# A change to a kernel

A Trainium2 kernel in Tile. Each change is traced through the code before it is run; then its result is given, and at the end why.

## The inputs

From the reference program:

~~~python
D_MODEL = 2048
BATCH = 1
SEQ = 256
DEPTH = 2
N_A_LAYERS = DEPTH // 2
N_B_LAYERS = DEPTH - N_A_LAYERS
EPS = 1e-6
GLA_HEADS = 4
GLA_KEY_DIM = D_MODEL // 2
GLA_VAL_DIM = D_MODEL
GLA_HEAD_K = GLA_KEY_DIM // GLA_HEADS
GLA_HEAD_V = GLA_VAL_DIM // GLA_HEADS
GLA_GATE_RANK = 16
GLA_GATE_NORMALIZER = 16.0
GLA_CHUNK = 64
MOBA_HEADS = 16
MOBA_HEAD_DIM = D_MODEL // MOBA_HEADS
MOBA_BLOCK = 256
MOBA_TOPK = 3
MOBA_Q_CHUNK = 32
REL_BUCKETS = 32
REL_MAX_DISTANCE = 128
FFN_HIDDEN = ((8 * D_MODEL // 3 + 255) // 256) * 256
CONV_WIDTH = 3
kernel_name = "yoco_gla_moba_convffn_t5bias"
_drawn_inputs = setup_inputs
def setup_inputs(seed: int = 0) -> dict:
    key = jax.random.key(seed)
    ks = jax.random.split(key, 21)
    f32 = jnp.float32
    def nrm(k, shape, scale):
        return jax.random.normal(k, shape, f32) * scale
    def gain(k, shape):
        return 1.0 + 0.02 * jax.random.normal(k, shape, f32)
    D, KD, VD, R = D_MODEL, GLA_KEY_DIM, GLA_VAL_DIM, GLA_GATE_RANK
    HD = MOBA_HEADS * MOBA_HEAD_DIM
    F = FFN_HIDDEN
    return {
        "x": nrm(ks[0], (BATCH, SEQ, D), 1.0),
        "gla_norm": gain(ks[1], (N_A_LAYERS, D)),
        "gla_w_in": nrm(ks[2], (N_A_LAYERS, D, 2 * KD + 2 * VD), D ** -0.5),
        "gla_gk_w1": nrm(ks[3], (N_A_LAYERS, D, R), D ** -0.5),
        "gla_gk_w2": nrm(ks[4], (N_A_LAYERS, R, KD), R ** -0.5),
        "gla_gk_b": nrm(ks[5], (N_A_LAYERS, KD), 0.1),
        "gla_o_norm": gain(ks[6], (N_A_LAYERS, GLA_HEAD_V)),
        "gla_w_out": nrm(ks[7], (N_A_LAYERS, VD, D), VD ** -0.5),
        "kv_norm": gain(ks[8], (D,)),
        "kv_w": nrm(ks[9], (D, 2 * HD), D ** -0.5),
        "k_norm_w": gain(ks[10], (MOBA_HEAD_DIM,)),
        "moba_norm": gain(ks[11], (N_B_LAYERS, D)),
        "moba_w_q": nrm(ks[12], (N_B_LAYERS, D, HD), D ** -0.5),
        "moba_q_norm": gain(ks[13], (N_B_LAYERS, MOBA_HEAD_DIM)),
        "moba_w_out": nrm(ks[14], (N_B_LAYERS, HD, D), HD ** -0.5),
        "rel_bias": nrm(ks[15], (REL_BUCKETS, MOBA_HEADS), 0.2),
        "ffn_norm": gain(ks[16], (DEPTH, D)),
        "ffn_w_up": nrm(ks[17], (DEPTH, D, 2 * F), D ** -0.5),
        "ffn_conv_w": nrm(ks[18], (DEPTH, CONV_WIDTH, 2 * F), CONV_WIDTH ** -0.5),
        "ffn_conv_b": nrm(ks[19], (DEPTH, 2 * F), 0.02),
        "ffn_w_down": nrm(ks[20], (DEPTH, F, D), F ** -0.5),
    }
def setup_inputs(seed=0):
    import zlib
    import numpy as np
    out = dict(_drawn_inputs(seed))
    spreads = {}
    factors = {'gla_o_norm': 4.389,
     'kv_norm': 8.0,
     'k_norm_w': 8.0,
     'moba_norm': 8.0,
     'moba_q_norm': 8.0,
     'ffn_norm': 3.051,
     'ffn_conv_b': 3.02,
     'rel_bias': 3.101}
    for name, (base, spread) in spreads.items():
        noise = np.random.default_rng([zlib.crc32(name.encode()), seed]).standard_normal(out[name].shape)
        drawn = base * np.exp(spread * noise) if base else spread * noise
        out[name] = __import__('jax').numpy.asarray(drawn.astype(out[name].dtype))
    for name, factor in factors.items():
        out[name] = (out[name] * factor).astype(out[name].dtype)
    return out
~~~

## The kernel

This version passes the check below. Parts that the changes do not touch are left out, as marked.

~~~python
import math
from contextlib import ExitStack, nullcontext
import concourse.bass as bass
import concourse.tile as tile
from concourse import mybir
from concourse._compat import with_exitstack
F32 = mybir.dt.float32
F32R = mybir.dt.float32r
I32 = mybir.dt.int32
AF = mybir.ActivationFunctionType
OP = mybir.AluOpType
AX = mybir.AxisListType
PSUM = bass.MemoryType.PSUM
DRAM = bass.MemoryType.DRAM
D = 2048
S = 256
KT = D // 128
NP = KT // 2
KD = 1024
VD = 2048
GH = 4
HV = VD // GH
MH = 16
F = 5632
FT = F // 128
EPS = 1e-6
NEG = -3.0e38
C_GN, C_KVN, C_MN, C_FN, C_ON, C_KN, C_QN, C_CW = 0, 16, 32, 48, 80, 84, 85, 86
C_CB = C_CW + 2 * 3 * 2 * FT
NC_COLS = C_CB + 2 * 2 * FT
def _order(text):
    return [(int(k.rstrip("+^")), k[len(k.rstrip("+^")):]) for k in text.split()]
LAG = 8
UP_LAG = (8, 11)
EARLY = (1, 3)
ASIDE = (5, 7, 9, 11, 13, 15, 16)
MADE = {5: 0, 17: (1, 4), 7: 1, 9: 2, 11: 3, 19: (4, 4), 13: 5, 15: 6, 16: 7, 12: 9, 14: 11, 10: 8, 8: 10, 18: 6, 6: 4}
FIRST = "0 1+ 2 3+ 4 5+ 7+ 6 9+ 11+ 8 13+ 15+ 10 16+ 17+ 18 19+ 12+ 14+ 20 21"
ORDERS = [[_order(FIRST), _order("0 2 4 6 1+ 3+ 5+ 7+ 9+ 11+ 13+ 18 15^ 14+ 16+ 17^ 19+ 12^ 10+ 8^ 20 21")],
          [_order(FIRST), _order("0 1+ 3+ 5+ 2 7+ 9+ 11+ 4 13^ 15+ 16+ 17^ 6+ 18^ 19+ 12^ 14+ 10^ 8+ 20 21")]]
def _tail(order):
    return min(3, len(order) - 1 - max(i for i, (_, seven) in enumerate(order) if seven))
class WeightStream:
    AHEAD = 2
    def __init__(self, tc, raw, parts):
        self.tc, self.nc, self.raw, self.parts = tc, tc.nc, raw, parts
        self.halves = []
        self.tiles, self.split = {}, {}
        self.n_dma = self.n_split = 0
        self.cuts, self.lead = {}, {}
        self.loads, self.holds, self.row = [], {}, None
        self.slot, self.first, self.x_low = None, None, None
    def _half(self, src, deep, far, home=""):
        self.halves.append((src, deep, far, home))
    @staticmethod
    def rows(w, g, c0, n=2048):
        return w[g, 128 * c0:128 * (c0 + n)].rearrange("(p c) -> p c", p=128)
    def add(self, w, g, cols, deep):
        for c0 in range(0, cols, 2048):
            n = min(2048, cols - c0)
            rows = self.rows(w, g, c0, n)
            for o in range(0, n, 1024):
                self._half(rows[:, o:o + 1024], deep, 7)
    def add_quads(self, w, g, order, parked):
        for i, (_, seven) in enumerate(order):
            rows = self.rows(w, g, 2048 * i)
            if seven:
                self._half(rows[:, 512:1024], True, 10)
                self._half(rows[:, 1024:2048], True, 10)
                for o in (0, 1024):
                    self._half(parked[g, i][:, o:o + 1024], True, 10, seven)
            else:
                for o in (0, 1024):
                    self._half(rows[:, o:o + 1024], True, 10)
    def buffer(self, name="wraw"):
        return self.raw.tile([128, 1024], F32, name=name, tag="half")
    def start(self, engine, dst, src):
        n = len(self.loads)
        with self.tc.issue_after(self.row) if self.row and n < 32 else nullcontext():
            d = engine.dma_start(dst, src)
        self.loads.append(d.ins)
        if engine is self.nc.sync:
            self.row = d.ins
        if n in self.holds:
            self.behind(d, self.holds[n])
        return d
    def behind(self, d, n):
        self.tc.add_manual_dep(d.ins, self.loads[n].name,
                               mybir.DependencyInfo(mybir.DependencyClass.Sync, mybir.DependencyReason.DATA))
    def _dma(self, upto):
        while self.n_dma < min(upto, len(self.halves)):
            n = self.n_dma
            src, _, _, home = self.halves[n]
            width = src.shape[1]
            t = self.slot([128, 1024], F32, "sums") if home == "^" else self.buffer("ahead" if home else "wraw")
            for a, b in self.cuts.get(n, ((0, width),)):
                self.load = self.start(self.nc.sync, t[:, a:b], src[:, a:b])
                for job in self.lead.get((n, a), ()):
                    job()
            self.tiles[n] = t[:, :width]
            self.n_dma += 1
    def prefetch(self, i):
        nc = self.nc
        while self.n_split < len(self.halves):
            n = self.n_split
            _, deep, far, _ = self.halves[n]
            if n > i + self.AHEAD + deep:
                break
            self._dma(n + 1)
            src = self.tiles.pop(n)
            hi = self.parts.tile([128, 1024], F32R, name="whi")
            lo = self.parts.tile([128, 1024], F32R, name="wlo")
            for a, b in ((0, 512), (512, 1024)) if n < 4 else ((0, src.shape[1]),):
                with self.tc.issue_after(self.first) if n + a else nullcontext():
                    self.high = nc.scalar.copy(hi[:, a:b], src[:, a:b])
                with nullcontext() if n + a else self.tc.issue_after(self.x_low):
                    self.low = nc.vector.tensor_sub(lo[:, a:b], src[:, a:b], hi[:, a:b].bitcast(F32))
            self.split[n] = (hi, lo)
            self.n_split += 1
            self._dma(n + 1 + far)
    def get(self, i, less=0):
        self.prefetch(i - less)
        return self.split.pop(i)
@with_exitstack
def trunk(ctx: ExitStack, tc: tile.TileContext, xT, cst, msk, w1p, w2a, w_k, w_qa, w_v2, w_v, w_gt, w_got2, w_got,
          w_up02, w_up0, w_dn0, w_kk, w_kv, w_mq2, w_mq, w_mot, w_up12, w_up1, w_dn1, rel, onehot, out):
    nc = tc.nc
    V, A, T = nc.vector, nc.scalar, nc.tensor
    keep = ctx.enter_context(tc.tile_pool(name="keep", bufs=1))
    big = ctx.enter_context(tc.tile_pool(name="big", bufs=32))
    raw = ctx.enter_context(tc.tile_pool(name="raw", bufs=10))
    parts = ctx.enter_context(tc.tile_pool(name="parts", bufs=4))
    tmp = ctx.enter_context(tc.tile_pool(name="tmp", bufs=6))
    small = ctx.enter_context(tc.tile_pool(name="small", bufs=2))
    acc_ps = ctx.enter_context(tc.tile_pool(name="acc_ps", bufs=3, space=PSUM))
    mis_ps = ctx.enter_context(tc.tile_pool(name="mis_ps", bufs=2, space=PSUM))
    dram = ctx.enter_context(tc.tile_pool(name="dram", bufs=1, space=DRAM))
    def slot(shape, dt, name):
        return big.tile(shape, dt, name=name, tag="slot")
    def temp(name, shape=(128, 2, S), dt=F32):
        return tmp.tile(list(shape), dt, name=name, tag="temp")
    def bank(name, shape):
        return mis_ps.tile(list(shape), F32, name=name, tag="bank")
    ws = WeightStream(tc, raw, parts)
    ahead = [[(g, i) for g, order in enumerate(orders) for i, (_, seven) in enumerate(order) if seven]
             for orders in ORDERS]
    parked = []
    for layer, todo in enumerate(ahead):
        t = dram.tile([len(todo), 128, 2048], F32, name=f"tsum{layer}")
        parked.append({at: t[n] for n, at in enumerate(todo)})
    plan = [(w_v2, 1, 16384), (w_k, 2, 8192), (w_qa, 2, 8192), (w_v, 2, 8192), (w_gt, 4, 8192), (w_got2, 1, 16384), (w_got, 2, 8192),
            (w_up02, 1, 16384), (w_up0, FT // 2 - 2, 8192), (w_dn0, 2, None),
            (w_mq2, 1, 16384), (w_mq, 2, 8192), (w_kk, 4, 8192), (w_kv, 4, 8192), (w_mot, 4, 8192),
            (w_up12, 1, 16384), (w_up1, FT // 2 - 2, 8192), (w_dn1, 2, None)]
    for w, groups, cols in plan:
        for g in range(groups):
            if cols:
                ws.add(w, g, cols, False)
            else:
                layer = int(w is w_dn1)
                ws.add_quads(w, g, ORDERS[layer][g], parked[layer])
    ws.slot = slot
    hs = [slot([128, 2, 2, S], F32, f"h{p}") for p in range(NP // 2)]
    h = [hs[p // 2][:, p % 2] for p in range(NP)]
    cs = keep.tile([128, NC_COLS], F32, name="cs")
    mk = keep.tile([128, 256], F32, name="mk")
    ones = keep.tile([128, 128], F32R, name="ones")
    one = keep.tile([128, 1], F32, name="one")
    kqw = keep.tile([128, 1], F32, name="kqw")
    mhalf = keep.tile([128, 8], F32, name="mhalf")
    V.memset(ones.bitcast(F32), 1.0)
    idle = slot([128, 512], F32R, "idle")
    nc.gpsimd.memset(idle.bitcast(F32), 0.0)
    junk = bank("junk", (128, 512))
    for _ in range(10):
        T.matmul(junk, ones, idle, start=True, stop=True)
    V.memset(one, 1.0)
    gn = keep.tile([128, KT], F32, name="gn")
    V.memset(mhalf, -0.5)
    def load_x(p):
        for i in range(2) if p == 0 else (slice(0, 2),):
            ws.start(nc.sync if p else A, h[p][:, i], xT[p].rearrange("a (b c) -> a b c", b=2)[:, i])
# ... lines 183 to 188 left out
    def load_rest():
        ws.holds.update((len(ws.loads) + i, 12) for i in range(4))
        ws.start(nc.sync, w1f.rearrange("a b c -> a (b c)"), w1p)
        ws.start(nc.sync, w2s, w2a)
        ws.start(nc.sync, cs, cst)
        ws.start(nc.sync, mk, msk)
# ... lines 195 to 200 left out
    def col(c):
        return gn[:, c - C_GN:c - C_GN + 1] if C_GN <= c < C_GN + KT else cs[:, c:c + 1]
    def make_xw(p, c, name):
        x = slot([128, 2, 2 * S], F32R, name)
        for i in range(2):
            n = col(c + 2 * p + i)
            if ws.x_low:
                hi = A.activation(x[:, i, :S], h[p][:, i, :], AF.Copy, scale=n)
                ws.first = ws.first or hi.ins
            else:
                V.tensor_scalar(x[:, i, :S], h[p][:, i, :], n, None, op0=OP.mult)
            low = V.scalar_tensor_tensor(x[:, i, S:], h[p][:, i, :], n, x[:, i, :S].bitcast(F32),
                                         op0=OP.mult, op1=OP.subtract)
            ws.x_low = ws.x_low or low.ins
        return x
    def add_squares(p, acc):
        if p == 0:
            A.activation(acc, h[p], AF.Square)
        else:
            sq = temp("hsq")
            A.activation(sq, h[p], AF.Square)
            V.tensor_add(acc, acc, sq)
    def rsqrt(dst, src, scale, shape):
        m = temp("rs_m", shape)
        V.tensor_scalar(m, src, scale, EPS, op0=OP.mult, op1=OP.add)
        y = temp("rs_y", shape)
        A.activation(y, m, AF.Ln)
        A.activation(y, y, AF.Exp, scale=-0.5)
        u = temp("rs_u", shape)
        A.activation(u, y, AF.Square)
        V.tensor_mul(u, u, m)
        V.tensor_scalar(u, u, -0.5, 1.5, op0=OP.mult, op1=OP.add)
        V.tensor_mul(dst, y, u)
    def spread_sum(ps, sq):
        halves_ = temp("sum_parts", dt=F32R)
        split(halves_[:, 0], halves_[:, 1], sq)
        for i in range(2):
            T.matmul(ps, ones, halves_[:, i], start=i == 0, stop=i == 1)
    def token_rstd(acc, columns):
        ps = bank("sum_h", (128, S + 2))
        V.tensor_add(acc[:, 0], acc[:, 0], acc[:, 1])
        spread_sum(ps[:, :S], acc[:, 0])
        n = S + 2 if columns else S
        if columns:
            sum_columns(ps[:, S:], acc)
        r = small.tile([128, S + 2], F32, name="rstd_h")
        rsqrt(r[:, :n], ps[:, :n], 1.0 / D, (128, n))
        return r[:, :S], r[:, S:]
    def sum_columns(ps, acc):
        for t in range(2):
            T.matmul(ps[:, t:t + 1], acc[:, 0, 128 * t:128 * t + 128], one, start=True, stop=True)
    def column_rstd(acc):
        ps = bank("sum_h", (128, 2))
        V.tensor_add(acc[:, 0], acc[:, 0], acc[:, 1])
        sum_columns(ps, acc)
        m, r = (small.tile([128, 2], F32, name=n) for n in ("mean_h", "col_h"))
        V.tensor_scalar(m, ps, 1.0 / D, EPS, op0=OP.mult, op1=OP.add)
        nc.gpsimd.tensor_tensor(r, m, mhalf[:, :2], op=OP.pow)
        return r
    cur = [0]
    later = []
    def after(steps, job):
        later.append((cur[0] + steps, job))
    def make_ahead(layer, w, steps):
        def work(at):
# ... lines 266 to 269 left out
            src = ws.rows(w, at[0], 2048 * at[1])
            for t, o in zip(two, (0, 1024)):
                with tc.issue_after(ws.load.ins):
                    nc.sync.dma_start(t, src[:, o:o + 1024])
            def turn(job):
                with tc.issue_after(ws.low.ins):
                    job()
            def store():
                for t, o in zip(two, (0, 1024)):
                    nc.gpsimd.dma_start(parked[layer][at][:, o:o + 1024], t)
            for i, job in enumerate(jobs):
                after(5 + i, lambda job=job: turn(job))
            after(8, store)
        for i, at in zip(steps, ahead[layer], strict=True):
            after(i, lambda at=at: work(at))
    def after_high():
        return tc.issue_after(ws.high.ins)
    def after_low():
        return tc.issue_after(ws.low.ins)
    def step(less=0):
        due = [job for at, job in later if at <= cur[0]]
        later[:] = [(at, job) for at, job in later if at > cur[0]]
        for job in due:
            job()
        halves_ = ws.get(cur[0], less)
        cur[0] += 1
        return halves_
    def gemm_tok(xs, groups=1):
        out_ = [acc_ps.tile([128, 2, 512], F32, name="acc") for _ in range(groups)]
# ... lines 299 to 312 left out
    def square(y, x, spread=False):
        def row(m, copy):
            xs_ = x[32 * m:32 * m + 32].rearrange("a t (n c b) -> a n t c b", c=4, b=32)
            for c in range(4):
                copy(y[32 * c:32 * c + 32, :, :, 32 * m:32 * m + 32], xs_[:, :, :, c])
        def row_behind(m):
            with after_high():
                row(m, A.copy)
        for m in range(4):
            if spread:
                after(2 + m, lambda m=m: row_behind(m))
            else:
                row(m, nc.gpsimd.tensor_copy)
    def squares(name, xs):
        x, y = slot([128, 2, 512], F32, name + "T"), slot([128, 4, S], F32, name)
        for t in range(2):
            with after_low():
                V.transpose(x[:, t], xs[t])
        square(y.rearrange("p n (t s) -> p n t s", t=2), x, True)
        return y
    def rows(xs):
        return lambda kt: xs[kt // 2][:, kt % 2, :]
    def bc(r):
        return r[:, None, :S].to_broadcast([128, 2, S])
    def split(dst_hi, dst_lo, src):
        A.copy(dst_hi, src)
        V.tensor_sub(dst_lo, src, dst_hi.bitcast(F32))
    class Norm:
        def __init__(self, c, name, rows=True, columns=False):
            self.c, self.name, self.rows, self.columns, self.xs = c, name, rows, columns, {}
            self.acc = keep.tile([128, 2, S], F32, name="acc_sq", tag="acc_sq")
        def operand(self, p):
            self.xs[p] = make_xw(p, self.c, self.name)
        def feed(self, p):
            self.operand(p)
            add_squares(p, self.acc)
        def close(self):
            if self.rows:
                self.rstd, self.col = token_rstd(self.acc, self.columns)
            else:
                self.col = column_rstd(self.acc)
    make_ahead(0, w_dn0, [24 + 9 * i for i in range(len(ahead[0]))])
    nrm = Norm(C_GN, "xw", columns=True)
    for p in range(2):
        nrm.operand(p)
# ... lines 358 to 362 left out
    def first_squares(p):
        with tc.issue_after(ws.high.ins):
            add_squares(p, nrm.acc)
# ... lines 366 to 369 left out
    def v_out(v, ps, n):
        r0, r1 = (n.col[:, t:t + 1] for t in range(2))
        A.activation(v[0][:, 0, :], ps[:, 0, :], AF.Copy, scale=r0)
        V.scalar_tensor_tensor(v[0][:, 1, :], ps[:, 0, :], r0, v[0][:, 0, :].bitcast(F32),
                               op0=OP.mult, op1=OP.subtract)
        A.activation(v[1], ps[:, 1, :], AF.Copy, scale=r1)
    def mix(out_, v, n, ph, pl, p1):
        vh, vl = v[0][:, 0, n:n + 128], v[0][:, 1, n:n + 128]
        T.matmul(out_, vh, ph, start=True, stop=False)
        T.matmul(out_, vh, pl, start=False, stop=False)
        T.matmul(out_, vl, ph, start=False, stop=False)
        T.matmul(out_[:, 128:], v[1][:, n:n + 128], p1, start=False, stop=True)
    w1s = [slot([128, 8, 128], F32R, f"w1s{i}") for i in range(2)]
    w2t = slot([81, KD], F32R, "w2t")
    zst = slot([81, S], F32R, "zst")
    for t in w1s + [w2t, zst]:
        ws.behind(nc.gpsimd.memset(t.bitcast(F32), 0.0), -1)
    smask = slot([128, 2 * S], F32, "smask")
    nc.gpsimd.memset(smask, 1.0)
    nc.gpsimd.memset(smask.rearrange("p (c j) -> p c j", j=64)[:, :, 0:1], 0.0)
    zaug = slot([17, S], F32, "zaug")
    nc.gpsimd.memset(zaug, 1.0)
    la = [slot([128, 2, 2 * S], F32, f"la{i}") for i in range(2)]
    ng = [slot([128, 2, 2 * S], F32, f"ng{i}") for i in range(2)]
    bt = [slot([128, 2, 2 * S], F32, f"bcum{i}") for i in range(2)]
    bcum = [bt[hd // 2][:, hd % 2].rearrange("p (a b) -> p a b", a=2) for hd in range(GH)]
    def gate_rank():
        zps = bank("z", (128, 512))
        for kt in range(KT):
            T.matmul(zps, w1s[kt // 8][:, kt % 8, :], xs(kt), start=kt == 0, stop=kt == KT - 1)
        zt, zl = temp("zt", (16, S)), temp("zl", (16, S))
        A.copy(zt, zps[:16, S:])
        A.copy(zl, zps[32:48, :S])
        V.tensor_add(zt, zt, zl)
        V.tensor_add(zt, zt, zps[:16, :S])
        V.tensor_mul(zaug[:16, :], zt, nrm.rstd[:16, :S])
        A.copy(zst[0:17], zaug)
        A.copy(zst[32:49], zaug)
        V.tensor_sub(zst[64:81], zaug, zst[0:17].bitcast(F32))
    def gate_logits(hd):
        gp = bank("gk", (128, 2, S))
        for i in range(2):
            T.matmul(gp[:, i, :], w2t[:, (2 * hd + i) * 128:(2 * hd + i + 1) * 128], zst,
                     start=True, stop=True)
        gp = gp.rearrange("p a b -> p (a b)")
        A.activation(la[hd // 2][:, hd % 2], gp, AF.Abs)
        A.activation(ng[hd // 2][:, hd % 2], gp, AF.Relu, scale=-1.0 / 16.0)
    def gate_decay(i):
        A.activation(la[i], la[i], AF.Exp, scale=-1.0)
        A.activation(la[i], la[i], AF.Ln, bias=1.0)
        V.scalar_tensor_tensor(la[i], la[i], -1.0 / 16.0, ng[i], op0=OP.mult, op1=OP.subtract)
        for j in range(2):
            V.tensor_tensor_scan(bt[i][:, j], smask, la[i][:, j], 0.0, OP.mult, OP.add)
    def gate_split():
        for i in range(2):
            split(w1s[i][:, :, :16], w1s[i][:, :, 32:48], w1f[:, 8 * i:8 * i + 8, :])
        A.copy(w2t[0:17], w2s)
        A.copy(w2t[64:81], w2s)
        V.tensor_sub(w2t[32:49], w2s, w2t[0:17].bitcast(F32))
    after(12, gate_split)
# ... lines 430 to 436 left out
    def chunks(t):
        return t.rearrange("p a (c j) -> p a c j", j=64)
    def tiles(t):
        return t.rearrange("p a (c j) -> p a c j", j=128)
    kie, qq, dec = [], [], []
    def turned(ps, name, scale):
        us = [temp(name, (128, 512)) for _ in range(2)]
        for t in range(2):
            with after_high():
                A.activation(us[t], ps[:, t, :], AF.Copy, scale=scale[:, t:t + 1])
        return squares(name, us)
    def key(hd, k):
        b = bcum[hd]
        d = small.tile([128, 2, 4], F32, name="dec", bufs=4)
# ... lines 451 to 457 left out
        with after_low():
            V.tensor_mul(ke[:, :, :, 0, :], tiles(k), tiles(eb))
        A.copy(ke[:, :, :, 1, 64:], ke[:, :, :, 0, 64:])
        db = temp("db")
        V.tensor_sub(chunks(db), last.to_broadcast([128, 2, 4, 64]), chunks(b))
        A.activation(db, db, AF.Exp)
        V.tensor_mul(ke[:, :, :, 1, :64], tiles(k)[:, :, :, :64], tiles(db)[:, :, :, :64])
        V.tensor_mul(qk[:, :, 384:448], ke[:, :, 0, 1, :64], d[:, :, 1:2].to_broadcast([128, 2, 64]))
        V.tensor_mul(qk[:, :, 448:512], k[:, :, 64:128], db[:, :, 64:128])
        kie.append(ke)
        qq.append(qk)
        dec.append(d)
    def key_turn(g, ps):
        y = turned(ps, "k", nrm.col)
        for i in range(2):
            after(LAG + i, lambda i=i: key(2 * g + i, y[:, 2 * i:2 * i + 2]))
    for g in range(2):
        ps = gemm_tok(xs)
        after(0, lambda g=g, ps=ps: key_turn(g, ps))
# ... lines 477 to 495 left out
    def gla_values(hd):
# ... lines 497 to 499 left out
        for c in range(2):
            op = bank("oT", (128, 2, S))
            for i in range(2):
                n = (2 * c + i) * 128
                mix(op[:, i, :], v, n, attr[:, hd % 2, 0], attr[:, hd % 2, 1], at[:, 256:384])
            A.copy(o[:, 2 * c:2 * c + 2, :], op)
            A.activation(sq[:, 2 * c:2 * c + 2, :], op, AF.Square)
        V.tensor_add(sq[:, 0:2, :], sq[:, 0:2, :], sq[:, 2:4, :])
        V.tensor_add(sq[:, 0, :], sq[:, 0, :], sq[:, 1, :])
        heads[hd]["o"], heads[hd]["sq"] = o, sq
    def gla_norm(hd):
        sq = heads[hd].pop("sq")
        rp = bank("sum_o", (128, S))
        spread_sum(rp, sq[:, 0, :])
        r = rstd_o[:, hd, :]
        rsqrt(r, rp, 1.0 / HV, (128, S))
        heads[hd]["r"] = r
    def query(hd, q):
        eb = temp("eb")
        with after_high():
            A.activation(eb, bcum[hd], AF.Exp)
        qk = qq[hd]
        with after_low():
            V.tensor_mul(qk[:, :, :S], q, eb)
        A.copy(qk[:, :, 256:320], qk[:, :, 128:192])
        V.tensor_mul(qk[:, :, 320:384], qk[:, :, 192:256], dec[hd][:, :, 2:3].to_broadcast([128, 2, 64]))
        for lag, job in ((2, gla_scores), (9 if hd == 3 else 4, gla_values), (11 if hd == 3 else 6, gla_norm)):
            after(lag, lambda job=job, hd=hd: job(hd))
    qcol = small.tile([128, 2], F32, name="qcol", bufs=1)
    def query_turn(g, ps):
        if g == 0:
            V.tensor_scalar(qcol, nrm.col, 1.0 / 16.0, None, op0=OP.mult)
        y = turned(ps, "q", qcol)
        for i in range(2):
            after(LAG + i, lambda i=i: query(2 * g + i, y[:, 2 * i:2 * i + 2]))
    for g in range(2):
        ps = gemm_tok(xs)
        after(0, lambda g=g, ps=ps: query_turn(g, ps))
    for hd in (2, 3):
        ps = gemm_tok(xs)
        after(0, lambda hd=hd, ps=ps: v_out(vg[hd], ps, nrm))
    go = {}
    def gate_out(p, g):
        hd, c = p // 2, p % 2
        with after_low():
            V.tensor_mul(g, g, bc(heads[hd]["r"]))
        for i in range(2):
            V.scalar_tensor_tensor(g[:, i, :], heads[hd]["o"][:, 2 * c + i, :], col(C_ON + 2 * c + i),
                                   g[:, i, :], op0=OP.mult, op1=OP.mult)
        gx = slot([128, 2, 2 * S], F32R, "go")
        split(gx[:, :, :S], gx[:, :, S:], g)
        go[p] = gx
    def gate_turn(g, ps):
        us = [temp("g", (128, 512)) for _ in range(2)]
        for t in range(2):
            A.activation(us[t], ps[:, t, :], AF.Silu, scale=nrm.col[:, t:t + 1])
        y = squares("gate", us)
        for i in range(2):
            after(LAG + i, lambda i=i: gate_out(2 * g + i, y[:, 2 * i:2 * i + 2]))
    for g in range(4):
        ps = gemm_tok(xs)
        after(0, lambda g=g, ps=ps: gate_turn(g, ps))
    def project(xs, kts, norms, two):
        def join(p, y):
            with after_low():
                V.tensor_add(h[p], h[p], y)
            for n in norms:
                n.feed(p)
        def turn(g, ps):
            y = squares("out", [ps[:, t, :] for t in range(2)])
            for i in range(2):
                after(LAG + i, lambda i=i: join(2 * g + i, y[:, 2 * i:2 * i + 2]))
# ... lines 572 to 580 left out
    aside = dram.tile([2, len(ASIDE), 128, 768], F32R, name="aside")
    def room(k, hid_k, kept):
        n = len(combos)
        if n % 4 < 3:
            rooms.append(slot([128, 4, 2, 128], F32R, "comb"))
            combos[k] = [(rooms[-1][:, f, 0], rooms[-1][:, f, 1]) for f in range(3)]
        else:
            combos[k] = [(c[:, 3, 0], c[:, 3, 1]) for c in rooms[-3:]]
        combos[k].append((hid_k[:, 0, 128:S], hid_k[:, 0, S + 128:]) if kept else
                         (rooms[-1][:, 3, 0], rooms[-1][:, 3, 1]))
        return rooms[-1] if n % 4 < 3 else None
    def sums(halves_):
        (a0, a1), (b0, b1) = halves_
        t = temp("comb", (128, 4, 128))
        V.tensor_add(t[:, 0], a1, b1)
        V.tensor_sub(t[:, 1], t[:, 0], a0)
        V.tensor_sub(t[:, 2], a0, a1)
        V.tensor_sub(t[:, 3], b0, t[:, 1])
        return t
    def combine(k, hid_k, halves_, kept=True):
        own = room(k, hid_k, kept) if k not in combos else rooms_of[k]
        t = sums(halves_)
        if own is not None and not kept:
            return split(own[:, :, 0], own[:, :, 1], t)
        if own is not None:
            split(own[:, 0:3, 0], own[:, 0:3, 1], t[:, 0:3])
        else:
            for f in range(3):
                split(*combos[k][f], t[:, f])
        split(*combos[k][3], t[:, 3])
    def put_aside(layer, k, hid_k, halves_):
        t = sums(halves_)
        c = slot([128, 3, 2, 128], F32R, "aside")
        split(c[:, :, 0], c[:, :, 1], t[:, 0:3])
        nc.gpsimd.dma_start(aside[layer, ASIDE.index(k)], c.rearrange("a b c d -> a (b c d)"))
        split(hid_k[:, 0, 128:S], hid_k[:, 0, S + 128:], t[:, 3])
    def take_back(layer, k, hid_k):
        own = room(k, hid_k, True)
        nc.gpsimd.dma_start(own[:, 0:3].rearrange("a b c d -> a (b c d)"), aside[layer, ASIDE.index(k)])
    def combine_parts(k, hid, kept):
        t = temp("whole")
        with tc.issue_after(ws.low.ins):
            V.tensor_add(t, hid[k][:, :, :S], hid[k][:, :, S:])
        combine(k, hid[k], [(t[:, i, :128], t[:, i, 128:]) for i in range(2)], kept)
    def ffn(layer, nrm, then):
# ... lines 626 to 630 left out
        def turn_up(g, ps):
            x = slot([128, 2, 512], F32, "uT")
            us = [temp("up", (128, 512)) for _ in range(2)]
            for t in range(2):
                with after_high():
                    A.activation(us[t], ps[:, t, :], AF.Copy, scale=nrm.col[:, t:t + 1])
                with after_low():
                    V.transpose(x[:, t], us[t])
            y = slot([128, 2, 2, S], F32, "up")
            square(y.rearrange("p j i (t s) -> p (j i) t s", t=2), x, g < 19)
            for jj in range(2):
                after(UP_LAG[jj], lambda jj=jj: conv(g, jj, y[:, jj]))
# ... lines 643 to 658 left out
        def gate(g, jj, au):
            with after_high():
                A.activation(au[:, 0, :], au[:, 0, :], AF.Silu)
            with after_low():
                V.tensor_mul(au[:, 0, :], au[:, 0, :], au[:, 1, :])
            if jj == 0:
                hid.append(slot([128, 2, 2 * S], F32R, "hid"))
            split(hid[g][:, jj, :S], hid[g][:, jj, S:], au[:, 0, :])
            whole[jj] = (au[:, 0, :128], au[:, 0, 128:])
            if jj and (g in EARLY or g in ASIDE):
                two = [whole[0], whole[1]]
                after(1, lambda: combine(g, hid[g], two) if g in EARLY else put_aside(layer, g, hid[g], two))
# ... lines 671 to 677 left out
    def down(layer, hid, ready, jobs):
        sevens = [{k for k, seven in order if seven} for order in ORDERS[layer]]
        done = set(EARLY)
        for b, order in enumerate(ORDERS[layer]):
# ... lines 682 to 695 left out
            low = acc_ps.tile([128, 2, 512], F32, name="acc")
            p = {2: low[:, 0], 3: low[:, 1], 4: bank("p4", (128, 512)), 8: bank("p8", (128, 512))}
            left = dict.fromkeys(range(1, 9), 0)
            for k, seven in order:
# ... lines 700 to 702 left out
            def prods(*todo):
                w = step()
                for n, _, _ in todo:
                    if n not in p:
                        two = acc_ps.tile([128, 2, 512], F32, name="acc")
                        p.update({n: two[:, 0], {1: 6, 5: 7}[n]: two[:, 1]})
                for xi, wi in ((0, 0), (1, 0), (0, 1)):
                    for n, x, f in todo:
                        left[n] -= 1
                        T.matmul(p[n], x[xi], w[wi][:, 512 * f:512 * f + 512], start=n not in begun, stop=left[n] == 0)
                        begun.add(n)
            def part(k, i, t):
                x = hid[k][:, i, 128 * t:]
                return x[:, :128], x[:, S:S + 128]
            def comb(k, f):
                return combos[k][f]
# ... lines 719 to 742 left out
    def u_sums(p, r):
        u3 = temp("u3", (128, 512))
        if r is None:
            r = [temp(f"c{i}", (128, 512)) for i in (0, 1)] + [u3, temp("c3", (128, 512))]
            A.copy(r[0], p[1])
            V.tensor_add(r[1], r[0], p[6])
            V.tensor_add(u3, r[1], p[7])
# ... lines 750 to 752 left out
        u2 = temp("u2", (128, 512))
        A.copy(u2, p[1])
        V.tensor_add(r[0], r[0], p[1])
        V.tensor_add(u2, u2, p[6])
# ... lines 757 to 763 left out
    hscr = dram.tile([2, 128, D], F32, name="hscr")
    def turn_h(p):
        x = temp("hT", (128, 2, 8, 32))
        with tc.issue_after(ws.low.ins):
            V.transpose(x.rearrange("p i q b -> p (i q b)"), h[p].rearrange("p i s -> p (i s)"))
        to = hscr.rearrange("t (q a) d -> a (t q) d", a=32)
        for m in range(4):
            for i in range(2):
                c0 = 256 * p + 128 * i + 32 * m
                with tc.issue_after(ws.load.ins):
                    nc.sync.dma_start(to[:, :, c0:c0 + 32], x[32 * m:32 * m + 32, i])
    def last_down(hid):
        def ready(b, p):
            r = []
            for t in range(2):
                for c in range(2):
                    x = temp("res", (128, 512))
                    nc.gpsimd.dma_start(x, hscr[t, :, 1024 * b + 512 * c:1024 * b + 512 * c + 512])
                    r.append(x)
            u_sums(p, r)
            def end(c, ns):
                for t, n in enumerate(ns):
                    x = r[2 * t + c]
                    V.tensor_add(x, x, p[n])
                    c0 = 1024 * b + 512 * c
                    (A if n == 8 else nc.sync).dma_start(out[t, :, c0:c0 + 512], x)
            return end
        down(1, hid, ready, {})
    hspill = dram.tile([NP, 128, 2 * S], F32, name="hspill")
    def park(p):
        nc.gpsimd.dma_start(hspill[p], h[p].rearrange("a b c -> a (b c)"))
    def first_down(hid, nrm):
        rscr = dram.tile([4, 2, 2, 32, 4, 256], F32, name="rscr")
# ... lines 797 to 814 left out
        def store(q, xs):
            for f in range(2):
                for m in range(4):
                    with tc.issue_after(ws.load.ins):
                        nc.sync.dma_start(rscr[q // 2, f, :, :, m].rearrange("c b x -> b c x"),
                                          xs[f][32 * m:32 * m + 32].rearrange("b (c x) -> b c x", c=2))
        def fetch(q):
            sums_back[q] = y = temp("rsum", (128, 512))
            with tc.issue_after(ws.load.ins):
                nc.sync.dma_start(y.rearrange("p (m x) -> p m x", m=4),
                                  rscr[q // 2, :, :, :, :, 128 * (q % 2):128 * (q % 2) + 128]
                                  .rearrange("f c b m x -> (f c b) m x"))
        def back(q):
            x = h[q].rearrange("p i (t m a) -> p (i t) m a", t=2, a=32)
            V.tensor_add(x, x, sums_back[q].rearrange("p (m f a) -> p f m a", m=4, a=32))
        def load_back(m):
            hs[m] = slot([128, 2, 2, S], F32, "h")
            for q in (2 * m, 2 * m + 1):
                h[q] = hs[m][:, q % 2]
                nc.gpsimd.dma_start(h[q], hspill[q].rearrange("a (b c) -> a b c", b=2))
        jobs = {}
        for i, job, n in ((0, load_back, 0), (0, load_back, 1), (4, back, 0), (4, back, 1), (5, back, 2), (5, back, 3),
                          (5, nrm.feed, 0), (7, nrm.feed, 1), (9, nrm.feed, 2), (11, nrm.feed, 3),
                          (15, load_back, 2), (16, load_back, 3)):
            jobs.setdefault(i, []).append(lambda job=job, n=n: job(n))
        def last_back(q):
            back(q)
            nrm.feed(q)
        down(0, hid, ready, {1: jobs})
        after(10, nrm.close)
    n_ffn = Norm(C_FN, "xw", rows=False)
    project(rows(go), KT, [n_ffn], True)
    for p in range(NP):
        after(6 + 2 * p, lambda p=p: park(p))
    n_q = Norm(C_MN, "xw", rows=False, columns=True)
    ffn(0, n_ffn, lambda hid: first_down(hid, n_q))
    with tc.issue_after(ws.low.ins):
        V.scalar_tensor_tensor(kqw, col(C_KN), 128.0 ** -0.5, col(C_QN), op0=OP.mult, op1=OP.mult)
    bias = []
    bscr = dram.tile([MH, 384], F32, name="bscr")
    def bias_rows():
        oh = slot([32, 384], F32, "oh")
        rl = small.tile([32, MH], F32, name="rl", bufs=1)
        nc.gpsimd.dma_start(oh, onehot)
        nc.gpsimd.dma_start(rl, rel)
        def rows_():
            bp = bank("biasrow", (MH, 384))
            T.matmul(bp, rl, oh, start=True, stop=True)
            brow = temp("brow", (MH, 384))
            A.copy(brow, bp)
            V.memset(brow[:, 0:127], NEG)
            after(2, lambda: nc.gpsimd.dma_start(bscr, brow))
        after(3, rows_)
    def bias_tile(g):
        t = slot([128, 4, S], F32, "bias")
        s = bscr[:]
        nc.gpsimd.dma_start(t, bass.AP(tensor=s.tensor, offset=s.offset + 4 * g * 384,
                                       ap=[[1, 128], [384, 4], [1, S]]))
        bias.append(t)
    qkscr = dram.tile([8, 4, 32, 4, 256], F32, name="qkscr")
    turns = iter(range(8))
    def head_norm(ps, name):
        t_, sq = slot([128, 4, 4, 2, 32], F32, name), slot([128, 2, 512], F32, "hsq")
        x, y = slot([128, 4, 256], F32, name + "T"), slot([128, 1024], F32, name)
        n = next(turns)
        for t in range(2):
            r = n_q.col[:, t:t + 1]
            A.activation(sq[:, t, :], ps[:, t, :], AF.Square, scale=r)
            A.activation(t_[:, :, :, t].rearrange("p c n b -> p n c b"),
                         ps[:, t, :].rearrange("p (n c b) -> p n c b", c=4, b=32), AF.Copy, scale=r)
        ss = small.tile([128, 8], F32, name="ss")
        V.tensor_reduce(ss.rearrange("p (h t) -> p t h", t=2), sq.rearrange("p t (h d) -> p t h d", d=128),
                        axis=AX.X, op=OP.add)
        V.tensor_scalar(ss, ss, 1.0 / 128, EPS, op0=OP.mult, op1=OP.add)
        rr, step = small.tile([128, 8], F32, name="rr"), small.tile([128, 8], F32, name="rstep")
        u = t_.rearrange("p c n t b -> p (n t) c b")
        def root():
            with after_high():
                if not qf[1:]:
                    A.preload_act_table_set("natural_log_exp_and_others")
                A.activation(rr, ss, AF.Ln)
                A.activation(rr, rr, AF.Exp, scale=-0.5)
        def scale():
            with after_low():
                V.scalar_tensor_tensor(step, rr, -0.5, rr, op0=OP.mult, op1=OP.mult)
                V.tensor_mul(step, step, ss)
                V.scalar_tensor_tensor(rr, step, 1.5, rr, op0=OP.add, op1=OP.mult)
                V.tensor_mul(u, u, rr[:, :, None, None].to_broadcast([128, 8, 4, 32]))
        def turn_squares():
            flat, x_ = t_.rearrange("p c n t b -> p (c n t b)"), x.rearrange("p c x -> p (c x)")
            for i in (0, 512):
                with after_low():
                    V.transpose(x_[:, i:i + 512], flat[:, i:i + 512])
        def store():
            for m in range(4):
                with tc.issue_after(ws.load.ins):
                    nc.sync.dma_start(qkscr[n, :, :, m].rearrange("c b x -> b c x"), x[32 * m:32 * m + 32])
        def load():
            with tc.issue_after(ws.load.ins):
                nc.sync.dma_start(y, qkscr[n].rearrange("c b m x -> (c b) (m x)"))
# ... lines 915 to 920 left out
    def tokens(x):
        return x.rearrange("p n (m i) -> p n m i", i=32)
    def query_part(y, c, whole, halves_):
        heads_ = y[:, 2 * c:2 * c + 2]
        hi, lo = halves_[:, :, 0, :], halves_[:, :, 1, :]
        with after_high():
            A.activation(tokens(whole[:, 2 * c:2 * c + 2, :]), heads_[:, :, 0], AF.Copy, scale=kqw)
            A.activation(tokens(hi), heads_[:, :, 1], AF.Copy, scale=kqw)
        with after_low():
            for i in range(2):
                a, b = (x[:, i].rearrange("p (m i) -> p m i", i=32) for x in (lo, hi.bitcast(F32)))
                V.scalar_tensor_tensor(a, heads_[:, i, 1], kqw, b, op0=OP.mult, op1=OP.subtract)
    def key_part(y, c, halves_):
        heads_ = y[:, 2 * c:2 * c + 2].rearrange("p n t m i -> p (n t) m i")
        hi, lo = (halves_[:, i].rearrange("p n (t m i) -> p (n t) m i", t=2, i=32) for i in range(2))
        with after_high():
            A.copy(hi, heads_)
        with after_low():
            V.tensor_sub(lo, heads_, hi.bitcast(F32))
    qf, kf, ox = [], [], []
    pts = [None] * MH
    p0s, p1s = [], []
    def softmax(hd):
        (q0, q1), (k0, k1) = qf[hd // 4], kf[hd // 4]
        q1, k1 = q1[hd // 2 % 2][:, hd % 2], k1[hd // 2 % 2][:, :, hd % 2]
        sp = bank("s", (128, 384))
        T.matmul(sp[:, 0:128].rearrange("p (m i) -> p m i", i=32), q0[:, hd % 4, :], k0[:, hd % 4, 0],
                 start=True, stop=True)
        for i, (a, b) in enumerate(((0, 0), (0, 1), (1, 0))):
            T.matmul(sp[:, 128:384], q1[:, a, :], k1[:, b, :], start=i == 0, stop=i == 2)
        s = temp("s", (128, 384))
        st = small.tile([128, 4], F32, name="st")
# ... lines 953 to 964 left out
    turned = dram.tile([MH, 12, 32, 128], F32, name="turned")
    def turn(hd):
        t = slot([128, 2, 384], F32, "pT")
        with tc.issue_after(ws.low.ins):
            V.transpose(t[:, 0], pts[hd])
        to = turned[hd].rearrange("f b (m a) -> m b f a", a=32)
        for m in range(4):
            nc.gpsimd.dma_start(to[m], t[32 * m:32 * m + 32, 0].rearrange("b (f a) -> b f a", a=32))
        nc.gpsimd.dma_start(t[:, 1].rearrange("k (j q) -> k j q", j=3),
                            turned[hd].rearrange("(j f) b q -> (f b) j q", f=4))
        pts[hd] = t[:, 1]
    def weights(hd):
        tp = pts[hd]
        if hd % 8 == 0:
            p1s.append(slot([128, 8, 128], F32, "p1"))
        if hd % 2 == 0:
            p0s.append(slot([128, 2, 2, S], F32R, "p0"))
        with tc.issue_after(ws.high.ins):
            split(p0s[-1][:, hd % 2, 0], p0s[-1][:, hd % 2, 1], tp[:, :256])
            A.copy(p1s[-1][:, hd % 8], tp[:, 256:])
    def values(v, p):
        op = bank("o", (128, 2, S))
        for i in range(2):
            hd = 2 * p + i
            p0 = p0s[p][:, i]
            mix(op[:, i, :], v, (hd % 4) * 128, p0[:, 0], p0[:, 1], p1s[hd // 8][:, hd % 8])
        o = slot([128, 2, 2 * S], F32R, "ox")
        split(o[:, :, :S], o[:, :, S:], op)
        ox.append(o)
    xkv = []
    make_ahead(1, w_dn1, [6, 14, 22, *range(80, 123, 6), *range(128, 291, 9)])
    after(8, bias_rows)
    for g, at in enumerate((20, 21, 28, 29)):
        after(at, lambda g=g: bias_tile(g))
# ... lines 999 to 1002 left out
    def query(g, ps):
        y = head_norm(ps, "q")
        if g % 2 == 0:
            q8.append(slot([128, 8, 128], F32, "q0"))
        q1 = slot([128, 4, 2, 128], F32R, "q1")
        f = (q8[-1][:, g % 2 * 4:g % 2 * 4 + 4], (q1[:, 0:2], q1[:, 2:4]))
        qf.append(f)
        for c in range(2):
            after(13 + c, lambda y=y, c=c, f=f: query_part(y, c, f[0], f[1][c]))
# ... lines 1012 to 1015 left out
        after(0, lambda g=g, ps=ps: query(g, ps))
# ... lines 1017 to 1023 left out
            def part(y=y, c=c, k1=k1):
                k1.append(slot([128, 2, 2, S], F32R, f"k1{c}"))
                key_part(y, c, k1[c])
# ... lines 1027 to 1044 left out
def _chunks(w):
    import numpy as np
    g, _, n = w.shape
    full = n // 2048 * 2048
    body = w[:, :, :full].reshape(g, 128, full // 2048, 2048).transpose(0, 2, 1, 3).reshape(g, -1)
    return np.ascontiguousarray(np.concatenate([body, w[:, :, full:].reshape(g, -1)], axis=1))
def _groups(w, width):
    k, n = w.shape
    return _chunks(w.reshape(k // 128, 128, n // width, width).transpose(2, 1, 0, 3)
                   .reshape(n // width, 128, -1))
def _both_groups(w):
    k, _ = w.shape
    return _chunks(w.reshape(k // 256, 2, 128, 2, 512).transpose(2, 0, 3, 1, 4).reshape(1, 128, -1))
def _quads(w, orders):
    import numpy as np
    k, n = w.shape
    q = w.reshape(k // 256, 2, 128, n // 1024, 2, 512).transpose(3, 2, 0, 1, 4, 5)
    q = np.stack([q[..., 0, 0, :], q[..., 0, 1, :], q[..., 1, 1, :], q[..., 1, 0, :]], axis=3)
    rows_ = []
    for g, order in enumerate(orders):
        n_tail = _tail(order)
        body = np.concatenate([q[g][:, k][:, [1, 0, 2, 3] if seven else [0, 1, 2, 3]].reshape(128, -1)
                               for k, seven in order[:-n_tail]], axis=1)
        tail = q[g][:, [k for k, _ in order[-n_tail:]]]
        tail = tail[:, :, [0, 3, 1, 2]].reshape(128, n_tail, 2, 2, 512).transpose(0, 2, 1, 3, 4)
        rows_.append(np.concatenate([body, tail.reshape(128, -1)], axis=1))
    return _chunks(np.stack(rows_))
def _interleaved(w):
    k, n = w.shape
    return w.reshape(k, 2, n // 256, 128).transpose(0, 2, 1, 3).reshape(k, n)
def _buckets():
    import numpy as np
    d = np.arange(256)
    big = 16 + (np.log(np.maximum(d, 1).astype(np.float32) / np.float32(16))
                / np.float32(math.log(8.0)) * np.float32(16)).astype(np.int32)
    b = np.where(d < 16, d, np.minimum(big, 31))
    oh = np.zeros((32, 384), np.float32)
    oh[b, 127 + d] = 1.0
    return oh
def kernel(**inputs):
    import numpy as np
    import concourse.bacc as bacc
    from concourse.bass_utils import run_bass_kernel_spmd
    a = {k: np.asarray(v) for k, v in inputs.items()}
    def cols(v):
        return np.ascontiguousarray(v.reshape(-1, 128).T)
    def slab(t):
        return np.ascontiguousarray(t.reshape(NP, 2, 128, S).transpose(0, 2, 1, 3)).reshape(NP, 128, 2 * S)
    cst = np.concatenate(
        [cols(a["gla_norm"][0]), cols(a["kv_norm"]), cols(a["moba_norm"][0]), cols(a["ffn_norm"][0]),
         cols(a["ffn_norm"][1]), cols(a["gla_o_norm"][0]), cols(a["k_norm_w"]), cols(a["moba_q_norm"][0])]
        + [cols(a["ffn_conv_w"][l]) for l in range(2)] + [cols(a["ffn_conv_b"][l]) for l in range(2)], axis=1)
    win = a["gla_w_in"][0]
    i = np.arange(128)
    msk = np.concatenate([np.eye(128, dtype=np.float32),
                          (i[None, :] >= i[:, None]).astype(np.float32)], axis=1)
    arrays = {
        "xT": slab(np.ascontiguousarray(a["x"][0].T)),
        "cst": np.ascontiguousarray(cst),
        "msk": np.ascontiguousarray(msk),
        "w1p": np.ascontiguousarray(a["gla_gk_w1"][0].reshape(KT, 128, 16).transpose(1, 0, 2)).reshape(128, -1),
        "w2a": np.ascontiguousarray(np.concatenate([a["gla_gk_w2"][0], a["gla_gk_b"]], axis=0)),
        "w_k": _groups(win[:, KD:2 * KD], 512),
        "w_qa": _groups(win[:, :KD], 512),
        "w_v2": _both_groups(win[:, 2 * KD:2 * KD + VD // 2]),
        "w_v": _groups(win[:, 2 * KD + VD // 2:2 * KD + VD], 512),
        "w_gt": _groups(win[:, 2 * KD + VD:], 512),
        "w_got2": _both_groups(a["gla_w_out"][0][:, :1024]),
        "w_got": _groups(a["gla_w_out"][0][:, 1024:], 512),
        "w_up02": _both_groups(_interleaved(a["ffn_w_up"][0])[:, :1024]),
        "w_up0": _groups(_interleaved(a["ffn_w_up"][0])[:, 1024:], 512),
        "w_dn0": _quads(a["ffn_w_down"][0], ORDERS[0]),
        "w_kk": _groups(a["kv_w"][:, :D], 512),
        "w_kv": _groups(a["kv_w"][:, D:], 512),
        "w_mq2": _both_groups(a["moba_w_q"][0][:, :1024]),
        "w_mq": _groups(a["moba_w_q"][0][:, 1024:], 512),
        "w_mot": _groups(a["moba_w_out"][0], 512),
        "w_up12": _both_groups(_interleaved(a["ffn_w_up"][1])[:, :1024]),
        "w_up1": _groups(_interleaved(a["ffn_w_up"][1])[:, 1024:], 512),
        "w_dn1": _quads(a["ffn_w_down"][1], ORDERS[1]),
        "rel": np.ascontiguousarray(a["rel_bias"]),
        "onehot": _buckets(),
    }
    nc = bacc.Bacc("TRN2", target_bir_lowering=False, num_devices=1, dynamic_dma_scratch_size=2048)
    args = [nc.dram_tensor(n, v.shape, mybir.dt.from_np(v.dtype), kind="ExternalInput").ap()
            for n, v in arrays.items()]
    args.append(nc.dram_tensor("out_0_dram", (2, 128, D), F32, kind="ExternalOutput").ap())
    with tile.TileContext(nc, schedule_with_timeline_sim=True) as tc:
        trunk(tc, *args)
    r = run_bass_kernel_spmd(nc, [arrays], core_ids=[0])
    y = np.asarray(r.results[0]["out_0_dram"])
    return np.ascontiguousarray(y.reshape(1, S, D))
~~~

## The check

Each version is built for the chip and then run in the instruction-level simulator with its race detector on. The run must end, and the outputs must be finite and agree with the reference within bounds. A version can fail by a data race, a semaphore race, a deadlock, NaN or inf, wrong values, a read of memory that it has not written, or a refusal by the build. The simulator fills memory that was never written with NaN and refuses most reads of bytes that still belong to an earlier tile. Tile gives a tile its slot at its first write; tiles of one tag take their slots in the order in which the code first writes them, while other ready work may be reordered; a deadlock over slots is found when the kernel is built.

## Change 1, to the kernel above

~~~diff
--- before.py
+++ after.py
@@ -123,7 +123,7 @@
         return self.split.pop(i)
 @with_exitstack
 def trunk(ctx: ExitStack, tc: tile.TileContext, xT, cst, msk, w1p, w2a, w_k, w_qa, w_v2, w_v, w_gt, w_got2, w_got,
-          w_up02, w_up0, w_dn0, w_kk, w_kv, w_mq2, w_mq, w_mot, w_up12, w_up1, w_dn1, rel, onehot, out):
+          w_up02, w_up0, w_dn0, w_kk, w_kv, w_mq2, w_mq, w_mot, w_up12, w_up1, w_dn1, rel, out):
     nc = tc.nc
     V, A, T = nc.vector, nc.scalar, nc.tensor
     keep = ctx.enter_context(tc.tile_pool(name="keep", bufs=1))
@@ -853,16 +853,13 @@
     bias = []
     bscr = dram.tile([MH, 384], F32, name="bscr")
     def bias_rows():
-        oh = slot([32, 384], F32, "oh")
-        rl = small.tile([32, MH], F32, name="rl", bufs=1)
-        nc.gpsimd.dma_start(oh, onehot)
+        rl = small.tile([MH, 32], F32, name="rl", bufs=1)
         nc.gpsimd.dma_start(rl, rel)
         def rows_():
-            bp = bank("biasrow", (MH, 384))
-            T.matmul(bp, rl, oh, start=True, stop=True)
             brow = temp("brow", (MH, 384))
-            A.copy(brow, bp)
-            V.memset(brow[:, 0:127], NEG)
+            nc.gpsimd.memset(brow[:, 0:127], NEG)
+            for bucket, d0, d1 in _buckets():
+                nc.gpsimd.tensor_copy(brow[:, 127 + d0:127 + d1], rl[:, bucket:bucket + 1].to_broadcast([MH, d1 - d0]))
             after(2, lambda: nc.gpsimd.dma_start(bscr, brow))
         after(3, rows_)
     def bias_tile(g):
@@ -1074,13 +1071,12 @@
     return w.reshape(k, 2, n // 256, 128).transpose(0, 2, 1, 3).reshape(k, n)
 def _buckets():
     import numpy as np
-    d = np.arange(256)
+    d = np.arange(257)
     big = 16 + (np.log(np.maximum(d, 1).astype(np.float32) / np.float32(16))
                 / np.float32(math.log(8.0)) * np.float32(16)).astype(np.int32)
-    b = np.where(d < 16, d, np.minimum(big, 31))
-    oh = np.zeros((32, 384), np.float32)
-    oh[b, 127 + d] = 1.0
-    return oh
+    b = np.where(d < 16, d, np.minimum(big, 31)).tolist()
+    starts = [d for d in range(257) if d in (0, 256) or b[d] != b[d - 1]]
+    return [(b[d0], d0, d1) for d0, d1 in zip(starts, starts[1:])]
 def kernel(**inputs):
     import numpy as np
     import concourse.bacc as bacc
@@ -1122,8 +1118,7 @@
         "w_up12": _both_groups(_interleaved(a["ffn_w_up"][1])[:, :1024]),
         "w_up1": _groups(_interleaved(a["ffn_w_up"][1])[:, 1024:], 512),
         "w_dn1": _quads(a["ffn_w_down"][1], ORDERS[1]),
-        "rel": np.ascontiguousarray(a["rel_bias"]),
-        "onehot": _buckets(),
+        "rel": np.ascontiguousarray(a["rel_bias"].T),
     }
     nc = bacc.Bacc("TRN2", target_bir_lowering=False, num_devices=1, dynamic_dma_scratch_size=2048)
     args = [nc.dram_tensor(n, v.shape, mybir.dt.from_np(v.dtype), kind="ExternalInput").ap()
~~~

### Trace

1. The hunks in order.
- Signature of `trunk`: drops the argument `onehot`.
- `bias_rows`: drops `oh` (tag "slot"), its DMA, the PSUM tile `bp` (tag "bank"), the matmul and `A.copy(brow, bp)`. `rl` becomes `[MH, 32]`. The NEG memset moves from VectorE to GpSimd. A loop of `nc.gpsimd.tensor_copy` fills `brow` (tag "temp", `[16, 384]`) from broadcast columns of `rl`. The store to `bscr` is unchanged.
- `_buckets`: `d` runs to 256, and it returns runs `(bucket, d0, d1)`.
- Host arrays: `rel` is transposed to `[16, 32]`, and `onehot` is removed.

2. Do the arguments still line up? `args` follows the order of `arrays`, then the output. The dict ends `"w_dn1"`, `"rel"`; the signature ends `w_dn1, rel, out`. `rel_bias` is `(32, 16)`, so its transpose is `(16, 32)`, equal to `rl` of `[MH, 32]`. `dma_start(rl, rel)` copies fp32 to fp32 with matching shapes.

3. The runs of `_buckets`, by hand. `starts` holds d = 0, d = 256 and every d where `b[d] != b[d - 1]`. The comprehension's `d` is local to it, and `b` is a Python list of 257 ints, so `b[256]` exists. For d = 0 to 15, `b[d] = d`, giving runs (0, 0, 1), (1, 1, 2) up to (15, 15, 16). From d = 16 the bucket is 16 + int(16 · ln(d/16) / ln 8).
- d = 16 gives 16; d = 18 gives 0.906, still 16; d = 19 gives 1.32, bucket 17. The run is (16, 16, 19).
- A middle run: bucket 24 starts at 16 · 8^0.5 = 45.25, so d = 46, and bucket 25 starts at 16 · 8^(9/16) = 51.5, so d = 52. The run is (24, 46, 52).
- Bucket 31 starts at 16 · 8^(15/16) = 112.4, so d = 113, and `np.minimum(big, 31)` holds it there.

`zip(starts, starts[1:])` pairs neighbours, so 256 appears only as an end. The last run is (31, 113, 256). There are 32 runs, and they cover d = 0 to 255 without gap.

4. Are the values those of the old matmul? The old product `rl.T @ oh` gave `rel_bias[b[d], head]` at column 127 + d for d = 0 to 255. The copy writes `rl[head, bucket]` into `brow[:, 127 + d0:127 + d1]`, the same number, with the same float32 formula for `b`. Columns 127 to 382 agree.

5. Which columns of `brow` are written? The memset covers `brow[:, 0:127]`, columns 0 to 126. The first run writes 127:128. The last writes `127 + 113:127 + 256`, that is 240:383, ending at column 382. The tile has 384 columns. In the passing version `A.copy(brow, bp)` wrote all 384, and column 383 was 0 because `oh` is zero there. That copy is gone, and no line of `rows_` writes column 383 under the name `brow`.

6. Who reads column 383? `after(2, lambda: nc.gpsimd.dma_start(bscr, brow))` reads the whole tile, 16 partitions × 384 columns, bytes 0 to 1535 of each. Column 383 is bytes 1532 to 1535. The read is certain, since the job is queued unconditionally at step 8 + 3 + 2 after the `after(8, bias_rows)` call.

7. What do those four bytes hold? `brow` comes from `tmp`, tag "temp", `bufs=6`, and the slot is sized to the largest tile of the tag, 2048 bytes per partition for `(128, 2, S)` or `(128, 512)` fp32. By this point the whole GLA layer and `ffn(0, ...)` have rotated through the six slots many times: "hsq", "up", "comb", "u3", "rsum" and "res"-sized tiles write all 128 partitions over all 2048 bytes. Of these, "res" belongs to `last_down` and comes later, so it does not count; the others precede. Bytes 1532 to 1535 on partitions 0 to 15 were therefore last written under an earlier tile's name. The simulator refuses most reads of bytes that still belong to an earlier tile, so the store to `bscr` is the likely failing instruction.

8. Would the stale column matter further on? `bias_tile` reads `ap=[[1, 128], [384, 4], [1, S]]` from offset `4 * g * 384`. The column within a row is partition + j, at most 127 + 255 = 382. Column 383 of `bscr` never reaches `bias`, so no NaN or wrong value would flow to the scores. The fault lies in the read of `brow` alone. The lines of `softmax` that consume `bias` are left out and do not bear on this.

9. Are the new operands legal? Both `brow` and `rl` are SBUF tiles; the Trainium skill, page "GPSIMD Engine Reference", bars this engine from PSUM and lists `memset` and `tensor_copy` among its operations. Both operands start at partition 0, span 16 partitions and are fp32 at element-aligned offsets. The source `rl[:, bucket:bucket + 1].to_broadcast([MH, d1 - d0])` keeps dim 0 as partitions and has the shape of the destination slice. The printed code uses `to_broadcast` only on VectorE, and on a step-0 source for GpSimd the Trainium skill does not say; a refusal by the build stays a small open possibility.

10. Order on GpSimd. The same page warns that consecutive Pool instructions are no barrier between Q7 cores. Here partitions 0 to 15 belong to core 0 only, the memset and the 32 copies write disjoint columns, and none reads what another wrote. The copies read `rl` after `dma_start(rl, rel)`, and the store reads `brow` after the copies; both are tile dependencies for which Tile emits the waits. Neighbouring GpSimd work (`store` of `parked`, `bias_tile`) touches neither `brow` nor `rl`.

11. Slots and removed waits. The removed matmul and `A.copy` carried waits only on `oh`, `rl`, `bp` and `brow`. One "slot" tile and one "bank" tile fewer lowers demand on those tags. The first write of `brow` is now the GpSimd memset, at the same place in `rows_`, so the order of first writes in tag "temp" is kept. `brow` is released after the store, which needs only the memset and copies, and those need no later "temp" slot, so no cycle forms. `rl` grows from 64 to 128 bytes per partition while being a single buffer; the growth is too small to sum.

12. Weighing. Arguments, bucket runs, values, ordering and slots hold. One fault is certain on every schedule: column 383 of `brow` has no writer, and `dma_start(bscr, brow)` reads it from a reused "temp" slot. A refusal of the broadcast source on GpSimd would come earlier but is supported by no printed line. The forecast is a refused read of another tile's bytes at the store to `bscr`.

Verdict before the run: it reads memory that it has not written, or goes out of bounds (chance of passing: 7 in 100).

### Result

The version read memory that it had not written, or went out of bounds.

~~~text
RuntimeError: Attempt to read data for sbuf tensor brow_10334 (id: 1868) accessed memory that's potentially conflicting with
  - rsum_10115 (line 141, id: 1825)
~~~

## Why change 1 failed

Another version passed the same check. Against the failing version:

~~~diff
--- before.py
+++ after.py
@@ -857,7 +857,7 @@
         nc.gpsimd.dma_start(rl, rel)
         def rows_():
             brow = temp("brow", (MH, 384))
-            nc.gpsimd.memset(brow[:, 0:127], NEG)
+            nc.gpsimd.memset(brow, NEG)
             for bucket, d0, d1 in _buckets():
                 nc.gpsimd.tensor_copy(brow[:, 127 + d0:127 + d1], rl[:, bucket:bucket + 1].to_broadcast([MH, d1 - d0]))
             after(2, lambda: nc.gpsimd.dma_start(bscr, brow))
~~~

`brow` has 384 columns. The memset writes `brow[:, 0:127]`, and the runs of `_buckets` write `127 + d0:127 + d1`, the last being (31, 113, 256), columns 240 to 382. Column 383, bytes 1532 to 1535 of partitions 0 to 15, has no writer. `nc.gpsimd.dma_start(bscr, brow)` is the one printed line that reads `brow`, and it reads the whole tile. The "temp" slot had held `rsum`, a `(128, 512)` fp32 tile filled over 2048 bytes per partition by the DMA in `fetch`. The message names the pair `brow_10334` and `rsum_10115` but not the bytes; column 383 follows from the code. The rule is the simulator's, as the check states it: most reads of bytes that still belong to an earlier tile are refused.

The same store stands in the passing kernel, where `A.copy(brow, bp)` wrote all 384 columns first. The repair `nc.gpsimd.memset(brow, NEG)` gives column 383 a writer, and the copies then overwrite columns 127 to 382. This cures the unwritten read and alters no value that is used.

By the code, only the checker objects: `bias_tile` reads at most column 127 + 255 = 382 of each `bscr` row, so the stale word never reaches `bias` (not run on a chip).

The trace in hindsight. The forecast was right. Steps 5 to 7 decided it: column 383 unwritten, read by the store, in a reused "temp" slot. Step 7 listed "rsum" among the earlier tenants, the tile that the message names. Its aside on "res" considered `last_down` alone, while the left-out `ready` of `first_down` is unseen; the finding does not rest on it. The result settles step 9's doubt: the build accepted the `to_broadcast` source on GpSimd, and the passing version keeps those copies, so that second possible fault was none in the simulator. The pass also confirms the values of steps 3 and 4 within the check's bounds.

To carry over. When one instruction that wrote a whole tile is replaced by writes to slices, add up the slice ranges against the tile's shape and compare them with every reader's range, a whole-tile DMA store included. A padding column that no later code uses still needs a writer when the store reads it from a reused slot.
